# Two-block trunk: gated spatial mixing, then dilated attention with merged groups

A Trainium2 kernel in Tile, and a series of changes to it. Each change is traced through the code, then its result is given.

Every input projection is a `Chunk` of seven Winograd products, and each product multiplies operands cut into a high and a low part, as `split` does, with three matmuls per pair accumulated in PSUM. The first block makes `v`, `u` and `z`, mixes `v` over tokens and adds the projected result to `x`; the second makes V, Q and K for three dilation groups in each of four `q`, runs attention in `Unit`s and merges the groups. In the second block `pipeline` prepares weights three tasks ahead, and `drive` counts the yields of the products in `now[0]` and, as `credit` allows, lets `step_side` place attention work between the matmuls. Inside `tc.manual_schedule` the PE keeps the order in which the code writes its work, while the other engines may reorder ready work. Buffers are slots shared by tag, such as "qk", "u", "V" and "wlo", and once all slots of a tag are taken a new tile waits until every reader of an older tile of its tag is done.

## The kernel

This version passes the check below. Parts that the changes do not touch are left out, as marked.

~~~python
from collections import deque
from contextlib import ExitStack
from itertools import chain
import concourse.bass as bass
import concourse.tile as tile
from concourse import mybir
from concourse._compat import with_exitstack
from concourse.masks import make_identity
F32 = mybir.dt.float32
F32R = mybir.dt.float32r
AF = mybir.ActivationFunctionType
ALU = mybir.AluOpType
P = 128
T = 1024
D = 1024
NT = T // P
NK = D // P
GW = 2048
NG = 8
HD = 64
RATE = 0.125
WAIT = 20
SOON = 300
SLOW = 4
RATE2 = 1.0
RATE3 = 0.16
RMS_EPS = 1e-6
LN_EPS = 1e-5
@with_exitstack
def trunk_kernel(
# ... lines 31 to 41 left out
    woa: bass.AP,
    wb: bass.AP,
    wob: bass.AP,
    cosd: bass.AP,
# ... lines 46 to 49 left out
):
    nc = tc.nc
    const = ctx.enter_context(tc.tile_pool(name="const", bufs=1))
    hpool = ctx.enter_context(tc.tile_pool(name="hpool", bufs=1))
    wp = ctx.enter_context(tc.tile_pool(name="wp", bufs=1))
    dram = ctx.enter_context(tc.tile_pool(name="dram", bufs=1, space=bass.MemoryType.DRAM))
    ps = ctx.enter_context(tc.tile_pool(name="ps", bufs=1, space=bass.MemoryType.PSUM))
    ident = const.tile([P, P], F32, name="ident")
    make_identity(nc, ident)
    nhalf = const.tile([P, 8], F32, name="nhalf")
    nc.vector.memset(nhalf, -0.5)
    x1d = dram.tile([T, D], F32, name="x1d")
    vd = [dram.tile([T, 256], F32, name=f"vd{g}") for g in range(NG)]
    yad = [dram.tile([P, T], F32, name=f"yad{c}") for c in range(16)]
    ybd = [dram.tile([P, T], F32, name=f"ybd{c}") for c in range(6)]
    od = [[[dram.tile([P, T], F32, name=f"od{q}_{pr}_{g}") for g in range(3)] for pr in range(2)] for q in range(4)]
    sd = [[dram.tile([T, 12], F32, name=f"sd{q}_{pr}") for pr in range(2)] for q in range(4)]
    wd = [[dram.tile([3, 2, T], F32, name=f"wd{q}_{pr}") for pr in range(2)] for q in range(4)]
    PSB = {"mm": 3, "s": 2, "t": 2, "o": 1}
    def psum(tag, shape, name):
        return ps.tile(shape, F32, tag=tag, bufs=PSB[tag], name=name)
    def mm3(pso, l_hi, l_lo, r_hi, r_lo, start, stop, chained=False):
        nc.tensor.matmul(out=pso, lhsT=l_hi, rhs=r_hi, start=start, stop=False, skip_group_check=chained)
        nc.tensor.matmul(out=pso, lhsT=l_hi, rhs=r_lo, start=False, stop=False, skip_group_check=chained)
        nc.tensor.matmul(out=pso, lhsT=l_lo, rhs=r_hi, start=False, stop=stop, skip_group_check=chained)
    def add(out, a, b, eng=None):
        (eng or nc.vector).tensor_tensor(out=out, in0=a, in1=b, op=ALU.add)
    def sub(out, a, b, eng=None):
        (eng or nc.vector).tensor_tensor(out=out, in0=a, in1=b, op=ALU.subtract)
    def mul(out, a, b, eng=None):
        (eng or nc.vector).tensor_tensor(out=out, in0=a, in1=b, op=ALU.mult)
    def split(hi, lo, src, lo_eng=None):
        nc.scalar.copy(out=hi, in_=src)
        sub(lo, src, hi.bitcast(F32), lo_eng)
    def rstd_of(pool, sq, name, given=None):
        ms = pool.tile([P, 1], F32, tag="ms", name=f"ms_{name}", bufs=4) if pool else given[:, 0:1]
        add(ms, sq[:, 0:1], sq[:, 1:2])
        nc.vector.tensor_scalar(out=ms, in0=ms, scalar1=1.0 / D, scalar2=RMS_EPS, op0=ALU.mult, op1=ALU.add)
        r = pool.tile([P, 1], F32, tag="rstd", name=f"rstd_{name}", bufs=4) if pool else given[:, 1:2]
        nc.gpsimd.tensor_tensor(out=r, in0=ms, in1=nhalf[:, 0:1], op=ALU.pow)
        return r
    def squares(pool, sq, dh, src, name, junk=None):
        if junk is None:
            junk = pool.tile([P, 512], F32, tag="junk", bufs=1, name=f"jk_{name}_{dh}")
        nc.scalar.activation(out=junk, in_=src, func=AF.Square, accum_out=sq[:, dh:dh + 1])
    def new_ops(name, which=range(1, 8), ops=None):
        his, los = ops or ({}, {})
        for i in which:
            his[i] = hpool.tile([P, 4, 512], F32R, tag=f"ohi{i}", name=f"{name}_hi{i}")
            los[i] = hpool.tile([P, 4, 512], F32R, tag=f"olo{i}", name=f"{name}_lo{i}")
        return his, los
    flip = [0]
    def put_op(ops, i, a, t, name):
        flip[0] ^= 1
        pt = psum("s" if flip[0] else "t", [P, 4, P], f"pt_{name}_{i}")
        for j in range(4):
            nc.tensor.transpose(out=pt[:, j, :], in_=a[:, j * P:(j + 1) * P], identity=ident)
        split(ops[0][i][:, :, t * P:(t + 1) * P], ops[1][i][:, :, t * P:(t + 1) * P], pt)
    def put_top(ops, h0, t, name):
        put_op(ops, 1, h0[:, 0:512], t, name)
        put_op(ops, 2, h0[:, 512:1024], t, name)
    def put_rest(pool, ops, h0, h1, t, name, first):
        a11, a12, a21, a22 = h0[:, 0:512], h0[:, 512:1024], h1[:, 0:512], h1[:, 512:1024]
        s1 = pool.tile([P, 512], F32, tag="sums", bufs=2, name=f"sums_{name}")
        add(s1, a21, a22)
        sub(a21, a11, a21, first)
        sub(a11, s1, a11, nc.gpsimd)
        sub(a12, a12, a11, nc.gpsimd)
        for i, a in ((4, a22), (5, s1), (7, a21), (6, a11), (3, a12)):
            put_op(ops, i, a, t, name)
    HALVES = (slice(0, 512), slice(512, 1024))
    def norm_rows(pool, h, xt, gb, name):
        sq = pool.tile([P, 2], F32, tag="sqn", name=f"sqn_{name}", bufs=4)
        for dh in range(2):
            squares(pool, sq, dh, xt[:, HALVES[dh]], name)
        r = rstd_of(pool, sq, name)
        for hs_ in HALVES:
            nc.vector.scalar_tensor_tensor(out=h[:, hs_], in0=xt[:, hs_], scalar=r, in1=gb[:, hs_], op0=ALU.mult, op1=ALU.mult)
    def wtile(pool, tag, shape, dt, name):
        return pool.tile(shape, dt, tag=tag, bufs=WBUF[id(pool)][tag], name=name)
    WBUF = {id(wp): {"wraw": 5, "wt": 3, "whi": 4, "wlo": 4}}
    class Right:
        def __init__(self, pool, src, shape, name):
            self.pool, self.src, self.shape, self.name = pool, src, shape, name
            self.b, self.raws, self.ops = {}, {}, {}
        def load(self):
            for j in (0, 2, 1, 3):
                self.b[j] = wtile(self.pool, "wraw", self.shape, F32, f"wb{j}_{self.name}")
                nc.sync.dma_start(out=self.b[j], in_=self.src(j))
        def only(self, i):
            j = {1: 0, 2: 2}[i]
            self.raws = {i: wtile(self.pool, "wraw", self.shape, F32, f"we{j}_{self.name}")}
            nc.sync.dma_start(out=self.raws[i], in_=self.src(j))
            self.get(i)
        def sums(self):
            b11, b12, b21, b22 = (self.b[j] for j in range(4))
            t1, t2, t4 = (wtile(self.pool, "wt", self.shape, F32, f"wt{j}_{self.name}") for j in (1, 2, 4))
            sub(t1, b12, b11, nc.gpsimd)
            sub(t2, b22, t1, nc.gpsimd)
            sub(b12, b22, b12, nc.gpsimd)
            sub(t4, b21, t2, nc.gpsimd)
            self.raws = {1: b11, 6: t2, 2: b21, 7: b12, 5: t1, 4: t4, 3: b22}
        def get(self, i):
            hi = wtile(self.pool, "whi", self.shape, F32R, f"whi{i}_{self.name}")
            lo = wtile(self.pool, "wlo", self.shape, F32R, f"wlo{i}_{self.name}")
            split(hi, lo, self.raws[i])
            self.ops[i] = (hi, lo)
    class Chunk:
        def __init__(self, name, tags, new, rights, product, consume, out=lambda th, ct: None, done=None, hooks=None):
            self.name, self.tags, self.new, self.rights = name, tags, new, rights
            self.product, self.consume, self.out, self.done = product, consume, out, done
            self.hooks = hooks or {}
            self.J = range(len(tags) // 3)
            self.loaded, self.ready = False, set()
        def load(self):
            if not self.loaded:
                self.loaded = True
                for w in self.rights:
                    w.load()
                for w in self.rights:
                    w.sums()
        def early(self, i):
            self.ready.add(i)
            for w in self.rights:
                w.only(i)
        def prep(self, i):
            if i not in self.ready:
                self.load()
                self.ready.add(i)
                for w in self.rights:
                    w.get(i)
        def banks(self, n):
            k = len(self.J)
            return [psum(t, [P, 512], f"p{n}{j}_{self.name}") for j, t in enumerate(self.tags[n * k:n * k + k])]
        def news(self, nm):
            return [self.new(f"{nm}_{j}_{self.name}") for j in self.J]
        def each(self, f, *lists):
            for j in self.J:
                f(*(x[j] for x in lists))
        def copied(self, nm, p):
            c = self.news(nm)
            self.each(lambda o, a: nc.scalar.copy(out=o, in_=a), c, p)
            return c
        def run(self, i):
            if i == 1:
                self.pb = self.banks(0)
            elif i == 2:
                self.pa = self.banks(1)
            elif i == 5:
                self.pc = self.banks(2)
            p = self.pa if i == 2 else self.pc if i in (5, 3) else self.pb
            yield from self.product(self, i, p, i in (1, 2, 5))
            if i == 1:
                self.s1 = self.copied("s1", p)
            elif i == 2:
                c = self.out(0, 0) or self.s1
                self.each(add, c, p, self.s1)
                self.consume(0, 0, c)
            elif i == 6:
                self.x1 = self.copied("x1", p)
            elif i == 7:
                x2 = self.copied("x2", p)
                c = self.out(1, 1) or x2
                self.each(add, c, self.pc, x2)
                self.consume(1, 1, c)
            elif i == 4:
                c = self.out(1, 0)
                if c:
                    self.each(lambda o, a: nc.scalar.copy(out=o, in_=a), c, p)
                self.consume(1, 0, c or p)
            elif i == 3:
                c = self.out(0, 1) or self.x1
                self.each(add, c, p, self.x1)
                self.consume(0, 1, c)
                if self.done:
                    self.done()
            if i in self.hooks:
                self.hooks[i]()
    def in_turn(chunks, early=False, banks=5):
        out, n = [], 0
        if early:
            a, b = chunks[:2]
            out = [(a, 1), (a, 2), (b, 1), (b, 2), (a, 6), (a, 5), (a, 7), (b, 6), (a, 4)]
            out += [(a, 3), (b, 5), (b, 7)] if banks == 3 else [(b, 5), (a, 3), (b, 7)]
            n = 2
        for c, last in zip(chunks[n:], [chunks[n - 1] if n else None, *chunks[n:]]):
            if banks == 3:
                out += [(c, 1), (last, 4), (last, 3), (c, 6), (c, 2), (c, 5), (c, 7)]
            else:
                out += [(c, 1), (last, 4), (c, 2), (last, 3), (c, 6), (c, 5), (c, 7)]
        out += [(chunks[-1], 4), (chunks[-1], 3)]
        return [(c, i) for c, i in out if c]
    def pipeline(tasks, ahead, then=()):
        full = [*tasks, *then]
        at = 0
        for n, (c, i) in enumerate(tasks):
            while at < min(len(full), n + ahead + 1):
                full[at][0].prep(full[at][1])
                at += 1
            for d, _ in full[at:at + 2]:
                d.load()
            yield from c.run(i)
    def proj_t(src, ops, new, name, consume, tags=("mm",) * 3, **more):
        w = Right(wp, lambda j: src[:, j], [P, 4, P], name)
        def product(chunk, i, pp, first):
            whi, wlo = w.ops[i]
            for k in range(4):
                mm3(pp[0], whi[:, k, :], wlo[:, k, :], ops[0][i][:, k, :], ops[1][i][:, k, :], first and k == 0, k == 3, True)
                yield
        if "out" in more:
            out = more.pop("out")
            more["out"] = lambda th, ct: [out(th, ct)]
        return Chunk(name, tags, new, [w], product, lambda th, ct, a: consume(th, ct, a[0]), **more)
    def run(gen):
        for _ in gen:
            pass
    actx = ExitStack()
    stp = actx.enter_context(tc.tile_pool(name="stp", bufs=1, reuse_waits="tile"))
    stats = stp.tile([P, NT, NG, 6], F32, name="stats")
    mv = stp.tile([P, NT, 2], F32, name="mv")
    lrs = stp.tile([P, NT], F32, name="lrs")
    lms = stp.tile([P, NT], F32, name="lms")
    aops = new_ops("a", (1, 2))
    with ExitStack() as vctx:
        vp = vctx.enter_context(tc.tile_pool(name="vp", bufs=1, reuse_waits="tile"))
        WBUF[id(vp)] = {"wraw": 4, "wt": 3, "whi": 3, "wlo": 3}
        sp = vctx.enter_context(tc.tile_pool(name="sp", bufs=1, reuse_waits="tile"))
        gb = sp.tile([P, D], F32, name="gb")
        row = {}
        a11 = sp.tile([P, 4, 512], F32, name="a11")
        def stand_in(tag, name):
            return hpool.tile([P, 4, 512], F32, tag=tag, name=name)
# ... lines 282 to 284 left out
        def newv(n):
            return vp.tile([P, 512], F32, tag="vu", bufs=11, name=f"v_{n}")
        def fast(out, a, b, op):
            nc.vector.scalar_tensor_tensor(out=out, in0=a, scalar=1.0, in1=b, op0=ALU.mult, op1=op)
        def load_row(t):
            row[t] = sp.tile([P, D], F32, tag="row", bufs=4, name=f"row{t}")
            nc.sync.dma_start(out=row[t], in_=x[t * P:(t + 1) * P, :])
        def norm_row(t):
            sq = sp.tile([P, 2], F32, tag="sq", bufs=4, name=f"sqa_{t}")
            junk = squared[:, t % 2 * 2:t % 2 * 2 + 2, :].rearrange("p a b -> p (a b)")
            nc.scalar.activation(out=junk, in_=row[t], func=AF.Square, accum_out=sq[:, 0:1])
            nc.vector.tensor_scalar(out=sq[:, 0:1], in0=sq[:, 0:1], scalar1=1.0 / D, scalar2=RMS_EPS, op0=ALU.mult, op1=ALU.add)
            nc.gpsimd.tensor_tensor(out=sq[:, 1:2], in0=sq[:, 0:1], in1=nhalf[:, 0:1], op=ALU.pow)
            for hs_ in HALVES:
                nc.vector.scalar_tensor_tensor(out=row[t][:, hs_], in0=row[t][:, hs_], scalar=sq[:, 1:2], in1=gb[:, hs_], op0=ALU.mult, op1=ALU.mult)
        def turn_row(t):
            th, ts = t // 4, slice(t % 4 * P, t % 4 * P + P)
            for ch in range(2):
                pt = psum("t", [P, 4, P], f"pta_{t}_{ch}")
                for j in range(4):
                    nc.tensor.transpose(out=pt[:, j, :], in_=row[t][:, (4 * ch + j) * P:(4 * ch + j + 1) * P], identity=ident)
                if th == 0:
                    hi, lo = (aops[n][1 + ch][:, :, ts] for n in range(2))
                    nc.scalar.copy(out=hi, in_=pt)
                    fast(lo, pt, hi.bitcast(F32), ALU.subtract)
                nc.scalar.copy(out=kept[th][ch][:, :, ts], in_=pt)
        def put(i, src, eng=None):
            new_ops("a", (i,), aops)
            for j in range(4):
                hi, lo = aops[0][i][:, j, :], aops[1][i][:, j, :]
                nc.scalar.copy(out=hi, in_=src[:, j, :])
                if eng:
                    sub(lo, src[:, j, :], hi.bitcast(F32), eng)
                else:
                    fast(lo, src[:, j, :], hi.bitcast(F32), ALU.subtract)
        def v_weights(cv):
            return [Right(pool, lambda j, kh=kh: wv[cv, kh, :, j], [P, 2, 256], f"v{cv}{kh}") for kh, pool in enumerate((wp, vp))]
        def v_chunk(cv):
            wk = v_weights(cv)
            def product(chunk, i, pp, first):
                for j in range(2):
                    for jj in range(2):
                        ts = slice((2 * j + jj) * P, (2 * j + jj + 1) * P)
                        for k in range(4):
                            whi, wlo = wk[k // 2].ops[i]
                            mm3(pp[j][:, jj * 256:jj * 256 + 256], aops[0][i][:, k, ts], aops[1][i][:, k, ts], whi[:, k % 2, :], wlo[:, k % 2, :], first and jj == k == 0, k == 3, True)
                return ()
            def consume(th, nh, aps):
                g = 2 * cv + nh
                for j in range(2):
                    o = newv(f"c10_{j}_v{cv}") if (th, nh) == (1, 0) else aps[j]
                    nc.scalar.activation(out=o, in_=aps[j], func=AF.Gelu)
                    for jj in range(2):
                        t = 4 * th + 2 * j + jj
                        nc.vector.bn_stats(out=stats[:, t, g, :], in_=o[:, jj * 256:jj * 256 + 256])
                    r0 = (4 * th + 2 * j) * P
                    nc.sync.dma_start(out=vd[g][r0:r0 + 2 * P, :].rearrange("(b p) c -> p b c", p=P), in_=o.rearrange("p (b c) -> p b c", c=256))
# ... lines 342 to 366 left out
        def each(op, out, l, r):
            for j in range(4):
                fast(out[:, j, :], l[:, j, :], r[:, j, :], op)
# ... lines 370 to 391 left out
    yp = actx.enter_context(tc.tile_pool(name="yp", bufs=1, reuse_waits="tile"))
    with ExitStack() as uctx:
        ap = uctx.enter_context(tc.tile_pool(name="ap", bufs=1, reuse_waits="tile"))
        def newa(n):
            return ap.tile([P, 512], F32, tag="u", bufs=13, name=f"a_{n}")
        AT = ("mm", "t", "mm")
        def uz_chunks(g):
            us, got = {}, {}
            def fetch():
                v = ap.tile([P, NT, 256], F32, tag="v", bufs=2, name=f"v{g}")
                nc.sync.dma_start(out=v, in_=vd[g].rearrange("(b p) c -> p b c", p=P))
                lgb = ap.tile([P, 256], F32, tag="lgb", bufs=2, name=f"lgb{g}")
                lbb = ap.tile([P, 256], F32, tag="lbb", bufs=2, name=f"lbb{g}")
                nc.sync.dma_start(out=lgb, in_=lng[g].partition_broadcast(P))
                nc.sync.dma_start(out=lbb, in_=lnb[g].partition_broadcast(P))
                ws = ap.tile([P, P], F32, tag="ws", bufs=2, name=f"ws{g}")
                nc.sync.dma_start(out=ws, in_=wst[g])
                nc.gpsimd.affine_select(out=ws, in_=ws, pattern=[[1, P]], compare_op=ALU.is_ge, fill=0.0, base=0, channel_multiplier=-1)
                bb = ap.tile([P, P], F32, tag="bb", bufs=2, name=f"bb{g}")
                nc.sync.dma_start(out=bb, in_=bsp[g].partition_broadcast(P))
                got.update(v=v, lgb=lgb, lbb=lbb, ws=ws, bb=bb)
            def normalise():
                v = got["v"]
                for t in range(NT):
                    nc.vector.tensor_scalar(out=v[:, t, :], in0=v[:, t, :], scalar1=mv[:, t, 0:1], scalar2=lrs[:, t:t + 1], op0=ALU.subtract, op1=ALU.mult)
                mul(v, v, got["lgb"].unsqueeze(1).broadcast_to([P, NT, 256]))
                add(v, v, got["lbb"].unsqueeze(1).broadcast_to([P, NT, 256]))
            def u_out(th, ct, c):
                o = newa(f"u10_{g}") if (th, ct) == (1, 0) else c
                nc.scalar.activation(out=o, in_=c, func=AF.Gelu)
                us[th, ct] = o
            def z_out(th, ct, c):
                v, ws, bb = got["v"], got["ws"], got["bb"]
                sz = newa(f"z10_{g}") if (th, ct) == (1, 0) else c
                nc.scalar.activation(out=sz, in_=c, func=AF.Silu)
                psv = psum("s", [P, 4, P], f"psv_{g}_{ct}_{th}")
                for j in range(4):
                    nc.tensor.matmul(out=psv[:, j, :], lhsT=v[:, 4 * th + j, ct * P:ct * P + P], rhs=ws, start=True, stop=True)
                sv = newa(f"sv_{g}_{ct}_{th}")
                add(sv.rearrange("p (n t) -> p n t", t=P), psv, bb.unsqueeze(1).broadcast_to([P, 4, P]))
                mul(sz, sz, us[th, ct], nc.gpsimd)
                mul(sv, sv, sz)
                nc.sync.dma_start(out=yad[2 * g + ct][:, th * 512:th * 512 + 512], in_=sv)
# ... lines 435 to 439 left out
    WK = 9
    bops = new_ops("b")
    with ExitStack() as octx:
        op = octx.enter_context(tc.tile_pool(name="op", bufs=1, reuse_waits="tile"))
        gpb = op.tile([P, D], F32, name="gpb")
        nc.sync.dma_start(out=gpb, in_=gpost[0].partition_broadcast(P))
        g1b = op.tile([P, D], F32, name="g1b")
# ... lines 447 to 449 left out
        def wout_unit(tiles, dh):
            nm = f"{dh}_{tiles[0]}_{len(tiles)}"
            ds_ = slice(dh * 512, dh * 512 + 512)
            h0, h1 = tiles[0] // 4, tiles[-1] // 4 + 1
            nt = len(tiles) // (h1 - h0)
            po = {}
            for t in tiles:
                turn[0] = (turn[0] + 1) % 4
                po[t] = psum("mm" if turn[0] else "o", [P, 512], f"po_{dh}_{t}")
                if t not in yts:
                    yts[t] = op.tile([P, D], F32, tag="wk", bufs=WK, name=f"yt_{t}")
                    sq2[t] = op.tile([P, 2], F32, tag="sq2", bufs=8, name=f"sq2_{t}")
            for c in range(16):
                wr = wtile(wp, "wraw", [P, 512], F32, f"wr_{nm}_{c}")
                nc.sync.dma_start(out=wr, in_=woa[c, dh])
                oh = wtile(wp, "whi", [P, 512], F32R, f"oh_{nm}_{c}")
                ol = wtile(wp, "wlo", [P, 512], F32R, f"ol_{nm}_{c}")
                split(oh, ol, wr)
                yr = yp.tile([P, h1 - h0, nt, P], F32, tag="yr", bufs=4, name=f"yr_{nm}_{c}")
                t0 = tiles[0] % 4 * P
                nc.sync.dma_start(out=yr.rearrange("p h n t -> p h (n t)"), in_=yad[c].rearrange("p (h t) -> p h t", h=2)[:, h0:h1, t0:t0 + nt * P])
                yh = yp.tile([P, len(tiles), P], F32R, tag="yh", bufs=3, name=f"yh_{nm}_{c}")
                yl = yp.tile([P, len(tiles), P], F32R, tag="yl", bufs=3, name=f"yl_{nm}_{c}")
                split(yh, yl, yr.rearrange("p h n t -> p (h n) t"))
                for n, t in enumerate(tiles):
                    mm3(po[t], yh[:, n, :], yl[:, n, :], oh, ol, c == 0, c == 15)
            for t in tiles:
                squares(op, sq2[t], dh, po[t], f"o{t}")
                mul(yts[t][:, ds_], po[t], gpb[:, ds_])
        def post(t):
            r = rstd_of(op, sq2[t], f"pa_{t}")
            xt = op.tile([P, D], F32, tag="wk", bufs=WK, name=f"xr_{t}")
            nc.sync.dma_start(out=xt, in_=x[t * P:(t + 1) * P, :])
            for hs_ in HALVES:
                nc.vector.scalar_tensor_tensor(out=xt[:, hs_], in0=yts[t][:, hs_], scalar=r, in1=xt[:, hs_], op0=ALU.mult, op1=ALU.add)
            nc.sync.dma_start(out=x1d[t * P:(t + 1) * P, :], in_=xt)
            norm_rows(op, yts[t], xt, g1b, f"b{t}")
            hs[t] = yts[t]
            if t < 4:
                put_top(bops, hs[t], t, f"b{t}")
            else:
                put_rest(op, bops, hs[t - 4], hs[t], t - 4, f"b{t - 4}", nc.vector)
        wout_unit((0, 1, 4, 5), 0)
        wout_unit((0, 1, 4, 5), 1)
        for t in (0, 4, 1, 5):
            post(t)
        wout_unit((2, 3, 6, 7), 0)
        wout_unit((2, 3), 1)
# ... lines 498 to 504 left out
    bp = bctx.enter_context(tc.tile_pool(name="bp", bufs=1, reuse_waits="tile"))
    def toks(a, g, b0, nb):
        if g == 0:
            return a[:, b0 * P:(b0 + nb) * P]
        if g == 1:
            n = b0 % 2
            return a.rearrange("p (l r) -> p r l", r=4)[:, b0 // 2, n * P:(n + nb) * P]
        return a.rearrange("p (l r) -> p r l", r=8)[:, b0, :]
    RUNS = (1, 4, 8)
    def by_token(a, g):
        return a if g == 0 else a.rearrange("p (l r) -> p r l", r=RUNS[g])
    def by_block(a, g):
        return a if g == 0 else a.rearrange("p (r l) -> p r l", r=RUNS[g])
    def block(a, g, b, prev=0):
        if g == 0:
            return a[:, (b - prev) * P:(b + 1) * P].rearrange("p (n l) -> p n l", l=P)
        if g == 1:
            return a.rearrange("p (n r l) -> p r n l", n=2, r=4)[:, b // 2, b % 2 - prev:b % 2 + 1, :]
        return a.rearrange("p (b n l) -> p b n l", b=8, n=1)[:, b]
    def half_of(a, g, th):
        if g == 2:
            return a.rearrange("p (b n l) -> p n b l", b=8, n=2)[:, th]
        return by_block(a[:, th * 512:th * 512 + 512], g)
    cos_t = bp.tile([P, T], F32, name="cos_t")
    sin_t = bp.tile([P, T], F32, name="sin_t")
    mask = bp.tile([P, 256], F32, name="mask")
    mask2 = bp.tile([P, P], F32, name="mask2")
    nc.sync.dma_start(out=cos_t, in_=cosd)
    nc.sync.dma_start(out=sin_t, in_=sind)
    nc.sync.dma_start(out=mask, in_=maskd)
    nc.sync.dma_start(out=mask2, in_=mask2d)
    def newb(n):
        return bp.tile([P, 512], F32, tag="u", bufs=8, name=f"b_{n}")
    def qk_tile(n):
        return bp.tile([P, T], F32, tag="qk", bufs=6, name=n)
    def v_tile(n):
        return bp.tile([P, D], F32, tag="V", bufs=2, name=n)
    VS, QK, SZ, TURN = {}, {}, {}, {}
    YL = {}
    def v_chunk(q, g):
        vts = {}
        def out(th, ct):
            if ct not in vts:
                vts[ct] = qk_tile(f"vt_{q}_{g}_{ct}")
            return vts[ct][:, th * 512:th * 512 + 512]
        def turned(pr):
            V = v_tile(f"V_{q}_{g}_{pr}").rearrange("p (b h d) -> p b h d", b=8, h=2)
            for b4 in range(2):
                pt = psum("t", [P, 4, P], f"pvt_{q}_{g}_{pr}_{b4}")
                for j in range(4):
                    nc.tensor.transpose(out=pt[:, j, :], in_=toks(vts[pr], g, 4 * b4 + j, 1), identity=ident)
                nc.scalar.copy(out=V[:, 4 * b4:4 * b4 + 4].rearrange("p j h d -> p j (h d)"), in_=pt)
            VS[q, g, pr] = V
            yield
        def done():
            TURN[q, g] = turned(1)
            later(turned(0), 4)
        return proj_t(wb[q * 10 + g * 3], bops, newb, f"bv{q}{g}", lambda th, ct, o: None, out=out, done=done)
    def qk_chunk(q, g, pr):
        nm = f"{q}_{g}_{pr}"
        got = {}
        def qk_out(th, xy, a):
            ts = slice(th * 512, th * 512 + 512)
            c = newb(f"c{xy}{th}_{nm}")
            mul(by_block(c, g), by_token(a, g), by_token(cos_t[:, ts], g))
            s_ = newb(f"s10_{nm}") if (th, xy) == (1, 0) else a
            mul(s_, a, sin_t[:, ts])
            got[th, xy] = (c, s_)
            if (th, 1 - xy) not in got:
                return
            if not QK.get((q, g, pr)):
                QK[q, g, pr] = (qk_tile(f"Q_{nm}"), qk_tile(f"K_{nm}"))
            Qt, Kt = QK[q, g, pr]
            xc, xs = got[th, 0]
            yc, ys = got[th, 1]
            sub(by_block(xc, g), by_block(xc, g), by_token(ys, g))
            add(by_block(yc, g), by_block(yc, g), by_token(xs, g))
            for i, (dst, o) in enumerate(((Qt, 0), (Qt, 64), (Kt, 0), (Kt, 64))):
                nc.sync.dma_start(out=half_of(dst[o:o + 32, :], g, th), in_=by_block(xc[32 * i:32 * i + 32, :], g))
                nc.sync.dma_start(out=half_of(dst[o + 32:o + 64, :], g, th), in_=by_block(yc[32 * i:32 * i + 32, :], g))
        def done():
            later(lambda: attention(q, g, pr), WAIT)
            if (q, g, pr) == (3, 2, 1):
                rate[0] = RATE3
        return proj_t(wb[q * 10 + g * 3 + 1 + pr], bops, newb, f"bqk{nm}", qk_out, done=done)
    def z_chunk(q):
        def z_out(th, ct, c):
            o = newb(f"z10_{q}") if (th, ct) == (1, 0) else c
            nc.scalar.activation(out=o, in_=c, func=AF.Silu)
            if q == 3:
                SZ[q, th, ct] = o
                return
            while (q, ct, th) not in merged:
                step_slow()
            y, kept = newb(f"y_{q}_{ct}_{th}"), ybd[2 * q + ct][:, HALVES[th]]
            nc.sync.dma_start(out=y, in_=kept)
            mul(o, o, y, nc.gpsimd)
            nc.sync.dma_start(out=kept, in_=o)
        return proj_t(wb[q * 10 + 9], bops, newb, f"bz{q}", z_out, hooks={2: lambda: prep(0), 7: lambda: prep(1)} if q == 3 else None)
    merged, through = set(), set()
    slow = deque()
    class Unit:
        def __init__(self, att, u):
            self.q, self.g, self.pr, self.st = att
            self.n = 4 if self.g == 2 else 2
            self.b, self.last = self.n * u, self.n * u + self.n == 8
            self.nm = f"{self.q}_{self.g}_{self.pr}_{u}"
            self.lone = self.g == 2
            if self.lone:
                self.use = [[j] for j in range(4)]
            else:
                self.use = [[2 * j + kk for kk in range(0 if self.prev(self.b + j) else 1, 2)] for j in range(2)]
            self.first = self.use[0][0]
        def prev(self, b):
            return (self.g == 0 and b > 0) or (self.g == 1 and b % 2 == 1)
        def scores(self):
            Qt, Kt = QK[self.q, self.g, self.pr]
            pss = [psum("s", [P, 512], f"s_{self.nm}_{hh}") for hh in range(2)]
            for j, use in enumerate(self.use):
                b, cs = self.b + j, slice(use[0] * P, use[-1] * P + P)
                for hh in range(2):
# ... lines 626 to 629 left out
            self.S = [bp.tile([P, 512], F32, tag="St", bufs=2, name=f"St_{self.nm}_{hh}") for hh in range(2)]
            with tc.high_priority(SOON):
                for j, use in enumerate(self.use):
                    cs = slice(use[0] * P, use[-1] * P + P)
                    mk = mask2 if self.lone else mask[:, use[0] % 2 * P:256]
                    for hh in range(2):
                        m, z = (self.st[:, self.b + j, hh, i:i + 1] for i in range(2))
                        nc.vector.tensor_tensor_reduce(
                            out=self.S[hh][:, cs], in0=pss[hh][:, cs], in1=mk, scale=-0.125, scalar=3.0e38,
                            op0=ALU.add, op1=ALU.min, accum_out=m)
# ... lines 640 to 653 left out
        def transp(self):
            self.PT = bp.tile([P, 2, 4, P], F32, tag="PT", bufs=2, name=f"PT_{self.nm}")
            pT = [psum("t", [P, 4, P], f"pT_{self.nm}_{hh}") for hh in range(2)]
            for hh in range(2):
                for use in self.use:
                    for k in use:
                        nc.tensor.transpose(out=pT[hh][:, k, :], in_=self.S[hh][:, k * P:k * P + P], identity=ident)
                with tc.high_priority(SOON):
                    nc.scalar.copy(out=self.PT[:, hh, self.first:], in_=pT[hh][:, self.first:])
        def values(self):
# ... lines 664 to 676 left out
            oT = bp.tile([P, 512], F32, tag="oT", bufs=1, name=f"oT_{self.nm}")[:, 0:w]
# ... lines 678 to 684 left out
    def attention(q, g, pr):
        st = bp.tile([P, 8, 2, 2], F32, tag="st", bufs=2, name=f"st_{q}_{g}_{pr}")
        units = [Unit((q, g, pr, st), u) for u in range(2 if g == 2 else 4)]
        return units[:2] + [TURN.pop((q, g))] + units[2:] if pr == 0 else units
    going = [None, None]
    def attend(unit):
        if going[0]:
            going[0].transp()
        if going[1]:
            going[1].values()
        if unit:
            unit.scores()
        going[:] = [unit, going[0]]
    def merge(q, pr, last=False):
# ... lines 699 to 704 left out
        mg = bp.tile([P, 8, 12], F32, tag="mg", bufs=1, name=f"mg_{nm}")
# ... lines 706 to 710 left out
        e = bp.tile([P, 3, 2, 8], F32, tag="e", bufs=1, name=f"e_{nm}")
        eg = [e[:, g].rearrange("p h b -> p b h") for g in range(3)]
        nc.vector.tensor_tensor(out=eg[1], in0=nmx[:, :, 0], in1=nmx[:, :, 1], op=ALU.min)
        nc.vector.tensor_tensor(out=eg[0], in0=eg[1], in1=nmx[:, :, 2], op=ALU.min)
        for g in (2, 1, 0):
            sub(eg[g], eg[0], nmx[:, :, g])
        nc.scalar.activation(out=e, in_=e, func=AF.Exp)
        for g in range(3):
# ... lines 719 to 721 left out
        add(total, total, sm[:, :, 2])
        nc.vector.reciprocal(out=total, in_=total)
        for g in range(3):
            mul(eg[g], eg[g], total)
# ... lines 726 to 732 left out
        wT = bp.tile([P, 512], F32, tag="oT", bufs=1, name=f"wTs_{nm}")[0:48, 0:P]
        nc.scalar.copy(out=wT, in_=wt_[0:48, :])
        nc.sync.dma_start(out=wd[q][pr].rearrange("g h (b i) -> (g h b) i", i=P), in_=wT)
        yield
        def load(th, g):
            o = bp.tile([P, 512], F32, tag="mo", bufs=2, name=f"mo_{nm}_{th}_{g}")
            w = bp.tile([P, 512], F32, tag="mw", bufs=1, name=f"mw_{nm}_{th}_{g}")
            src = od[q][pr][g]
            if g == 0:
                nc.sync.dma_start(out=o, in_=src[:, HALVES[th]])
            elif g == 1:
                nc.sync.dma_start(out=o.rearrange("p (r i) -> p r i", r=4), in_=src.rearrange("p (r n i) -> n p r i", r=4, n=2)[th])
            else:
                nc.sync.dma_start(out=o.rearrange("p (b i) -> p b i", b=8), in_=src.rearrange("p (b n i) -> n p b i", b=8, n=2)[th])
            for h in range(2):
                nc.sync.dma_start(out=w[64 * h:64 * h + 64, :], in_=wd[q][pr][g, h, HALVES[th]].partition_broadcast(64))
            return o, w
        def weighted(g, ow):
            o, w = ow
            wv_ = w.rearrange("p (i r) -> p i r", r=RUNS[g])
            mul(wv_, o.rearrange("p (r i) -> p i r", r=RUNS[g]), wv_)
            return w
        if last:
            def whole(tag):
                return bp.tile([P, D], F32, tag=tag, bufs=2, name=f"mw_{tag}_{nm}")
            wide = [whole("V"), None, cos_t] if pr == 0 else [sin_t, whole("PT"), whole("PT")]
            ws_ = [[w[:, hs_] for hs_ in HALVES] if w is not None else
                   [bp.tile([P, 512], F32, tag="mo", bufs=2, name=f"mwh_{nm}_{th}") for th in range(2)] for w in wide]
            def spread(g, h, cols, tile_, hs_):
                nc.sync.dma_start(out=tile_[64 * h:64 * h + 64, cols], in_=wd[q][pr][g, h, hs_].partition_broadcast(64))
# ... lines 763 to 791 left out
            yield
            add(acc, acc, weighted(2, ow2))
            nc.sync.dma_start(out=ybd[c][:, HALVES[th]], in_=acc)
            merged.add((q, pr, th))
            yield
    side = deque()
    credit, rate = [0.5], [RATE]
    now = [0]
    def later(work, wait=0):
        side.append((now[0] + wait, work))
    def step_side(force=False):
        while side:
            at, work = side[0]
            if at > now[0] and not force:
                return False
            if isinstance(work, Unit):
# ... lines 808 to 813 left out
                continue
            try:
                next(work)
                return True
            except StopIteration:
                side.popleft()
        if (force or rate[0] != RATE) and any(going):
            attend(None)
            return True
        return False
    def step_slow():
        while slow:
            try:
                next(slow[0])
                return
            except StopIteration:
                slow.popleft()
    def drive(gen):
        for _ in gen:
            now[0] += 1
            if now[0] % SLOW == 0:
                step_slow()
            credit[0] = min(credit[0] + rate[0], 2.0)
            if credit[0] >= 1.0:
                credit[0] -= 1.0
                step_side()
    htags = [f"o{w}{i}" for i in (6, 2, 5, 7, 4, 3) for w in ("hi", "lo")]
    WO = []
    def wo_tile(c, his, los):
        WO.append((his, los))
        for dh in range(2):
            wr = wtile(wp, "wraw", [P, 512], F32, f"bwr_{c}_{dh}")
            nc.sync.dma_start(out=wr, in_=wob[c, dh])
            split(his[dh], los[dh], wr)
    def prep(c):
        YL[c] = hpool.tile([P, 2, T], F32R, tag=htags[2 * c], name=f"yl{c}")
        w = hpool.tile([P, 2, D], F32R, tag=htags[2 * c + 1], name=f"wo{c}")
        wo_tile(c, *([w[:, i, hs_] for hs_ in HALVES] for i in range(2)))
        for th in range(2):
            yr = wtile(wp, "wt", [P, 512], F32, f"byr_{c}_{th}")
            nc.sync.dma_start(out=yr, in_=ybd[c][:, HALVES[th]])
            split(YL[c][:, 0, HALVES[th]], YL[c][:, 1, HALVES[th]], yr, nc.gpsimd)
    chunks = []
    for q in range(4):
        for g in range(3):
            chunks += [v_chunk(q, g), qk_chunk(q, g, 0), qk_chunk(q, g, 1)]
            if 0 < q < 3 and g == 1:
                chunks.append(z_chunk(q - 1))
    chunks += [z_chunk(2), z_chunk(3)]
    tasks = in_turn(chunks, True, 3)
    run(pipeline(tasks[:4], 3, tasks[4:]))
    with tc.manual_schedule(engines={mybir.EngineType.PE}):
        drive(pipeline(tasks[4:], 3))
    for c in (6, 7):
        YL[c] = hpool.tile([P, 2, T], F32R, tag=("ohi1", "olo1")[c - 6], name=f"yl{c}")
    while slow:
        step_slow()
    part = [(t, dh) for t in range(NT) for dh in range(2)]
    PO = {}
    def out_mm(t, dh, cs, tag):
        if (t, dh) not in PO:
            PO[t, dh] = psum(tag, [P, 512], f"bpo_{t}_{dh}")
        tsl = slice(t * P, (t + 1) * P)
        for c in cs:
            mm3(PO[t, dh], YL[c][:, 0, tsl], YL[c][:, 1, tsl], WO[c][0][dh], WO[c][1][dh], c == 0, c == 7)
    def fill():
        for c in range(6):
            if c < 4:
                prep(c + 2)
            for n in range(3):
                out_mm(*part[n], [c], "mm")
                yield
        while step_side(True):
            pass
        for c in (6, 7):
            wo_tile(c, *([wtile(wp, t_, [P, 512], F32R, f"{t_}o{c}{dh}") for dh in range(2)] for t_ in ("whi", "wlo")))
        for n, tag in ((3, "s"), (4, "s"), (5, "o"), (6, "t"), (7, "t")):
            for c in range(6):
                out_mm(*part[n], [c], tag)
                yield
    def ending():
        m = merge(3, 0, True)
        while step_side(True):
            if (3, 2, 0) in through:
                next(m, None)
            yield
        yield from m
        yield from merge(3, 1, True)
# ... lines 902 to 906 left out
    gqb = [bp.tile([P, 2, 256], F32, tag="St", bufs=2, name=f"gqb{dh}").rearrange("p a b -> p (a b)") for dh in range(2)]
    for dh in range(2):
        nc.sync.dma_start(out=gqb[dh], in_=gpost[1, HALVES[dh]].partition_broadcast(P))
    small = bp.tile([P, NT, 4], F32, tag="mg", bufs=1, name="small")
    for t in range(NT):
# ... lines 912 to 916 left out
        for dh in range(2):
            out_mm(t, dh, range(6 if (t, dh) in PO else 0, 8), "mm")
            squares(bp, sq, dh, PO[t, dh], f"bo{t}", bp.tile([P, 512], F32, tag="mo", bufs=2, name=f"jk_{t}_{dh}"))
# ... lines 920 to 925 left out
def _consts(np):
    inv = (1.0 / (np.float32(10000.0) ** (np.arange(0, HD, 2, dtype=np.float32) / np.float32(HD)))).astype(np.float32)
    ang = (np.arange(T, dtype=np.float32)[:, None] * inv[None, :]).astype(np.float32)
    cos = np.ascontiguousarray(np.tile(np.cos(ang).astype(np.float32).T, (4, 1)))
    sin = np.ascontiguousarray(np.tile(np.sin(ang).astype(np.float32).T, (4, 1)))
# ... lines 931 to 938 left out
def kernel(x, norm_pre, norm_post, a_w_in, a_ln_g, a_ln_b, a_w_s, a_b_s, a_w_out, b_w_in, b_w_out):
# ... lines 940 to 944 left out
    def blocks(w, n):
        return w.reshape(2, 4, P, 2, n).transpose(2, 0, 3, 1, 4).reshape(P, 4, 4, n)
# ... lines 947 to 988 left out
    for name, a in ins:
        arrays[f"in_{name}_dram"] = a
        args.append(nc.dram_tensor(f"in_{name}_dram", a.shape, mybir.dt.from_np(a.dtype), kind="ExternalInput").ap())
    args.append(nc.dram_tensor("out_0_dram", (T, D), F32, kind="ExternalOutput").ap())
# ... lines 993 to 997 left out
~~~

## The check

Each version is built for the chip and then run in the instruction-level simulator with its race detector on. The run must end, and the outputs must be finite and agree with the reference within bounds. A version can fail by a data race (a PSUM bank conflict among them), a semaphore race, a deadlock, NaN or inf, wrong values, a read of memory that it has not written, or a refusal by the build. The simulator fills memory that was never written with NaN and refuses most reads of bytes that still belong to an earlier tile. Tile gives a tile its slot at its first write; tiles of one tag take their slots in the order in which the code first writes them, while other ready work may be reordered; a deadlock over slots is found when the kernel is built.

## Change 1, to the kernel above

~~~diff
--- before.py
+++ after.py
@@ -19,7 +19,7 @@
 NG = 8
 HD = 64
 RATE = 0.125
-WAIT = 20
+WAIT = 16
 SOON = 300
 SLOW = 4
 RATE2 = 1.0
@@ -108,15 +108,17 @@
     def put_top(ops, h0, t, name):
         put_op(ops, 1, h0[:, 0:512], t, name)
         put_op(ops, 2, h0[:, 512:1024], t, name)
-    def put_rest(pool, ops, h0, h1, t, name, first):
+    def put_rest(pool, ops, h0, h1, t, name):
         a11, a12, a21, a22 = h0[:, 0:512], h0[:, 512:1024], h1[:, 0:512], h1[:, 512:1024]
         s1 = pool.tile([P, 512], F32, tag="sums", bufs=2, name=f"sums_{name}")
         add(s1, a21, a22)
-        sub(a21, a11, a21, first)
-        sub(a11, s1, a11, nc.gpsimd)
+        put_op(ops, 5, s1, t, name)
+        sub(a21, a11, a21)
+        sub(a11, s1, a11)
+        for i, a in ((6, a11), (7, a21), (4, a22)):
+            put_op(ops, i, a, t, name)
         sub(a12, a12, a11, nc.gpsimd)
-        for i, a in ((4, a22), (5, s1), (7, a21), (6, a11), (3, a12)):
-            put_op(ops, i, a, t, name)
+        put_op(ops, 3, a12, t, name)
     HALVES = (slice(0, 512), slice(512, 1024))
     def norm_rows(pool, h, xt, gb, name):
         sq = pool.tile([P, 2], F32, tag="sqn", name=f"sqn_{name}", bufs=4)
@@ -228,10 +230,10 @@
     def in_turn(chunks, early=False, banks=5):
         out, n = [], 0
         if early:
-            a, b = chunks[:2]
-            out = [(a, 1), (a, 2), (b, 1), (b, 2), (a, 6), (a, 5), (a, 7), (b, 6), (a, 4)]
-            out += [(a, 3), (b, 5), (b, 7)] if banks == 3 else [(b, 5), (a, 3), (b, 7)]
-            n = 2
+            a, b, c = chunks[:3]
+            out = [(d, i) for d in (a, b, c) for i in (1, 2)]
+            out += [(a, 5), (a, 6), (a, 7), (b, 6), (a, 4), (a, 3), (b, 5), (b, 7), (c, 6), (b, 4), (b, 3), (c, 5), (c, 7)]
+            n = 3
         for c, last in zip(chunks[n:], [chunks[n - 1] if n else None, *chunks[n:]]):
             if banks == 3:
                 out += [(c, 1), (last, 4), (last, 3), (c, 6), (c, 2), (c, 5), (c, 7)]
@@ -488,7 +490,7 @@
             if t < 4:
                 put_top(bops, hs[t], t, f"b{t}")
             else:
-                put_rest(op, bops, hs[t - 4], hs[t], t - 4, f"b{t - 4}", nc.vector)
+                put_rest(op, bops, hs[t - 4], hs[t], t - 4, f"b{t - 4}")
         wout_unit((0, 1, 4, 5), 0)
         wout_unit((0, 1, 4, 5), 1)
         for t in (0, 4, 1, 5):
@@ -534,9 +536,9 @@
     nc.sync.dma_start(out=mask, in_=maskd)
     nc.sync.dma_start(out=mask2, in_=mask2d)
     def newb(n):
-        return bp.tile([P, 512], F32, tag="u", bufs=8, name=f"b_{n}")
+        return bp.tile([P, 512], F32, tag="u", bufs=9, name=f"b_{n}")
     def qk_tile(n):
-        return bp.tile([P, T], F32, tag="qk", bufs=6, name=n)
+        return bp.tile([P, T], F32, tag="qk", bufs=5, name=n)
     def v_tile(n):
         return bp.tile([P, D], F32, tag="V", bufs=2, name=n)
     VS, QK, SZ, TURN = {}, {}, {}, {}
@@ -559,7 +561,7 @@
         def done():
             TURN[q, g] = turned(1)
             later(turned(0), 4)
-        return proj_t(wb[q * 10 + g * 3], bops, newb, f"bv{q}{g}", lambda th, ct, o: None, out=out, done=done)
+        return proj_t(wb[q * 10 + g * 3], bops, newb, f"bv{q}{g}", lambda th, ct, o: None, EARLY_TAGS["v"] if q == g == 0 else ("mm",) * 3, out=out, done=done)
     def qk_chunk(q, g, pr):
         nm = f"{q}_{g}_{pr}"
         got = {}
@@ -586,7 +588,7 @@
             later(lambda: attention(q, g, pr), WAIT)
             if (q, g, pr) == (3, 2, 1):
                 rate[0] = RATE3
-        return proj_t(wb[q * 10 + g * 3 + 1 + pr], bops, newb, f"bqk{nm}", qk_out, done=done)
+        return proj_t(wb[q * 10 + g * 3 + 1 + pr], bops, newb, f"bqk{nm}", qk_out, EARLY_TAGS["qk"] if q == g == 0 else ("mm",) * 3, done=done)
     def z_chunk(q):
         def z_out(th, ct, c):
             o = newb(f"z10_{q}") if (th, ct) == (1, 0) else c
@@ -601,6 +603,7 @@
             mul(o, o, y, nc.gpsimd)
             nc.sync.dma_start(out=kept, in_=o)
         return proj_t(wb[q * 10 + 9], bops, newb, f"bz{q}", z_out, hooks={2: lambda: prep(0), 7: lambda: prep(1)} if q == 3 else None)
+    EARLY_TAGS = {"v": ("mm", "o", "o"), "qk": ("mm", "o", "mm")}
     merged, through = set(), set()
     slow = deque()
     class Unit:
@@ -736,7 +739,7 @@
         yield
         def load(th, g):
             o = bp.tile([P, 512], F32, tag="mo", bufs=2, name=f"mo_{nm}_{th}_{g}")
-            w = bp.tile([P, 512], F32, tag="mw", bufs=1, name=f"mw_{nm}_{th}_{g}")
+            w = bp.tile([P, 512], F32, tag="mw", bufs=2, name=f"mw_{nm}_{th}_{g}")
             src = od[q][pr][g]
             if g == 0:
                 nc.sync.dma_start(out=o, in_=src[:, HALVES[th]])
@@ -795,7 +798,7 @@
             merged.add((q, pr, th))
             yield
     side = deque()
-    credit, rate = [0.5], [RATE]
+    credit, rate = [0.0], [RATE]
     now = [0]
     def later(work, wait=0):
         side.append((now[0] + wait, work))
@@ -861,9 +864,16 @@
                 chunks.append(z_chunk(q - 1))
     chunks += [z_chunk(2), z_chunk(3)]
     tasks = in_turn(chunks, True, 3)
-    run(pipeline(tasks[:4], 3, tasks[4:]))
+    for c, i in tasks[:4]:
+        c.early(i)
+    for n, (c, i) in enumerate(tasks[:6]):
+        run(c.run(i))
+        if n < 2:
+            tasks[n + 4][0].early(tasks[n + 4][1])
+        elif n < 4:
+            tasks[n + 4][0].prep(tasks[n + 4][1])
     with tc.manual_schedule(engines={mybir.EngineType.PE}):
-        drive(pipeline(tasks[4:], 3))
+        drive(pipeline(tasks[6:], 3))
     for c in (6, 7):
         YL[c] = hpool.tile([P, 2, T], F32R, tag=("ohi1", "olo1")[c - 6], name=f"yl{c}")
     while slow:
~~~

The change rebuilds the early schedule around three chunks with `EARLY_TAGS`, reorders `put_rest`, sets `WAIT` to 16 and starting `credit` to 0.0, and resizes `u`, `qk` and `mw`. Two things are to be checked: whether every reuse of the five `qk` slots follows its old tile's last PE reader in the manual order, and whether nine `u` slots carry the three early chunks through `qk_out`.

A product yields four times, so `now[0]` rises by four per task. From `credit` 0.0 at 0.125 a tick, `step_side` runs on every eighth tick. `qk_chunk(0, 0, 0)` ends product 3 at tick 44 and queues its attention for tick 60. One piece goes per call: units at 64 and 72, `TURN.pop((q, g))` at 80, units at 88 and 96. The fourth `scores` is the last use of that `Qt, Kt`.

`v_chunk(0, 1)` ends product 7 at tick 80, and the `add` behind it first writes the ct = 1 tile. The five `qk` slots hold Q and K of both pairs and the ct = 0 tile. The `add` reads `self.pc`, and product 3 accumulates there right after tick 88. Product 3 waits for the `add`, the `add` for a slot, the slot for `scores` at tick 96, which the manual order puts behind product 3.

At `(b, 4)` eight `u` tiles are live. `qk_out` adds two, and the second takes the slot of `ys`, whose last reader `sub` needs only the first. The `u` slots suffice; the `qk` circle stays closed.

Verdict: it deadlocks.

Result: the version deadlocked.

~~~text
DeadlockException: Deadlock detected!
Tile vt_0_1_1_8105 (needed by I-8106, InstTensorTensor from kernel.py::76) is waiting for a slot of tag 'qk' of pool 'bp' (bufs=5); all of that tag's slots are held by K_0_0_0_7800, K_0_0_1_7920, Q_0_0_0_7799, Q_0_0_1_7919, vt_0_1_0_8055.
Tile wb3_bqk0_1_1_8190 (needed by I-8191, InstDMACopy from kernel.py::140) is waiting for a slot of tag 'wraw' of pool 'wp' (bufs=5); all of that tag's slots are held by wb0_bqk0_1_1_8184, wb1_bqk0_1_0_7939, wb1_bqk0_1_1_8188, wb2_bqk0_1_1_8186, wb3_bqk0_1_0_7941.
Tile whi7_bqk0_1_0_8212 (needed by I-8214, InstTensorCopy from kernel.py::82) is waiting for a slot of tag 'whi' of pool 'wp' (bufs=4); all of that tag's slots are held by whi2_bqk0_1_0_8126, whi3_bv01_8074, whi5_bqk0_1_0_8180, whi6_bqk0_1_0_8107.
[cut]
~~~

## Change 2, to the kernel above

~~~diff
--- before.py
+++ after.py
@@ -19,7 +19,7 @@
 NG = 8
 HD = 64
 RATE = 0.125
-WAIT = 20
+WAIT = 16
 SOON = 300
 SLOW = 4
 RATE2 = 1.0
@@ -108,15 +108,17 @@
     def put_top(ops, h0, t, name):
         put_op(ops, 1, h0[:, 0:512], t, name)
         put_op(ops, 2, h0[:, 512:1024], t, name)
-    def put_rest(pool, ops, h0, h1, t, name, first):
+    def put_rest(pool, ops, h0, h1, t, name):
         a11, a12, a21, a22 = h0[:, 0:512], h0[:, 512:1024], h1[:, 0:512], h1[:, 512:1024]
         s1 = pool.tile([P, 512], F32, tag="sums", bufs=2, name=f"sums_{name}")
         add(s1, a21, a22)
-        sub(a21, a11, a21, first)
-        sub(a11, s1, a11, nc.gpsimd)
+        put_op(ops, 5, s1, t, name)
+        sub(a21, a11, a21)
+        sub(a11, s1, a11)
+        for i, a in ((6, a11), (7, a21), (4, a22)):
+            put_op(ops, i, a, t, name)
         sub(a12, a12, a11, nc.gpsimd)
-        for i, a in ((4, a22), (5, s1), (7, a21), (6, a11), (3, a12)):
-            put_op(ops, i, a, t, name)
+        put_op(ops, 3, a12, t, name)
     HALVES = (slice(0, 512), slice(512, 1024))
     def norm_rows(pool, h, xt, gb, name):
         sq = pool.tile([P, 2], F32, tag="sqn", name=f"sqn_{name}", bufs=4)
@@ -228,10 +230,10 @@
     def in_turn(chunks, early=False, banks=5):
         out, n = [], 0
         if early:
-            a, b = chunks[:2]
-            out = [(a, 1), (a, 2), (b, 1), (b, 2), (a, 6), (a, 5), (a, 7), (b, 6), (a, 4)]
-            out += [(a, 3), (b, 5), (b, 7)] if banks == 3 else [(b, 5), (a, 3), (b, 7)]
-            n = 2
+            a, b, c = chunks[:3]
+            out = [(d, i) for d in (a, b, c) for i in (1, 2)]
+            out += [(a, 5), (a, 6), (a, 7), (b, 6), (a, 4), (a, 3), (b, 5), (b, 7), (c, 6), (b, 4), (b, 3), (c, 5), (c, 7)]
+            n = 3
         for c, last in zip(chunks[n:], [chunks[n - 1] if n else None, *chunks[n:]]):
             if banks == 3:
                 out += [(c, 1), (last, 4), (last, 3), (c, 6), (c, 2), (c, 5), (c, 7)]
@@ -488,7 +490,7 @@
             if t < 4:
                 put_top(bops, hs[t], t, f"b{t}")
             else:
-                put_rest(op, bops, hs[t - 4], hs[t], t - 4, f"b{t - 4}", nc.vector)
+                put_rest(op, bops, hs[t - 4], hs[t], t - 4, f"b{t - 4}")
         wout_unit((0, 1, 4, 5), 0)
         wout_unit((0, 1, 4, 5), 1)
         for t in (0, 4, 1, 5):
@@ -534,9 +536,9 @@
     nc.sync.dma_start(out=mask, in_=maskd)
     nc.sync.dma_start(out=mask2, in_=mask2d)
     def newb(n):
-        return bp.tile([P, 512], F32, tag="u", bufs=8, name=f"b_{n}")
+        return bp.tile([P, 512], F32, tag="u", bufs=9, name=f"b_{n}")
     def qk_tile(n):
-        return bp.tile([P, T], F32, tag="qk", bufs=6, name=n)
+        return bp.tile([P, T], F32, tag="qk", bufs=5, name=n)
     def v_tile(n):
         return bp.tile([P, D], F32, tag="V", bufs=2, name=n)
     VS, QK, SZ, TURN = {}, {}, {}, {}
@@ -559,7 +561,7 @@
         def done():
             TURN[q, g] = turned(1)
             later(turned(0), 4)
-        return proj_t(wb[q * 10 + g * 3], bops, newb, f"bv{q}{g}", lambda th, ct, o: None, out=out, done=done)
+        return proj_t(wb[q * 10 + g * 3], bops, newb, f"bv{q}{g}", lambda th, ct, o: None, EARLY_TAGS["v"] if q == g == 0 else ("mm",) * 3, out=out, done=done)
     def qk_chunk(q, g, pr):
         nm = f"{q}_{g}_{pr}"
         got = {}
@@ -586,7 +588,7 @@
             later(lambda: attention(q, g, pr), WAIT)
             if (q, g, pr) == (3, 2, 1):
                 rate[0] = RATE3
-        return proj_t(wb[q * 10 + g * 3 + 1 + pr], bops, newb, f"bqk{nm}", qk_out, done=done)
+        return proj_t(wb[q * 10 + g * 3 + 1 + pr], bops, newb, f"bqk{nm}", qk_out, EARLY_TAGS["qk"] if q == g == 0 else ("mm",) * 3, done=done)
     def z_chunk(q):
         def z_out(th, ct, c):
             o = newb(f"z10_{q}") if (th, ct) == (1, 0) else c
@@ -601,6 +603,7 @@
             mul(o, o, y, nc.gpsimd)
             nc.sync.dma_start(out=kept, in_=o)
         return proj_t(wb[q * 10 + 9], bops, newb, f"bz{q}", z_out, hooks={2: lambda: prep(0), 7: lambda: prep(1)} if q == 3 else None)
+    EARLY_TAGS = {"v": ("mm", "o", "o"), "qk": ("mm", "o", "mm")}
     merged, through = set(), set()
     slow = deque()
     class Unit:
@@ -736,7 +739,7 @@
         yield
         def load(th, g):
             o = bp.tile([P, 512], F32, tag="mo", bufs=2, name=f"mo_{nm}_{th}_{g}")
-            w = bp.tile([P, 512], F32, tag="mw", bufs=1, name=f"mw_{nm}_{th}_{g}")
+            w = bp.tile([P, 512], F32, tag="mw", bufs=2, name=f"mw_{nm}_{th}_{g}")
             src = od[q][pr][g]
             if g == 0:
                 nc.sync.dma_start(out=o, in_=src[:, HALVES[th]])
@@ -861,9 +864,16 @@
                 chunks.append(z_chunk(q - 1))
     chunks += [z_chunk(2), z_chunk(3)]
     tasks = in_turn(chunks, True, 3)
-    run(pipeline(tasks[:4], 3, tasks[4:]))
+    for c, i in tasks[:4]:
+        c.early(i)
+    for n, (c, i) in enumerate(tasks[:6]):
+        run(c.run(i))
+        if n < 2:
+            tasks[n + 4][0].early(tasks[n + 4][1])
+        elif n < 4:
+            tasks[n + 4][0].prep(tasks[n + 4][1])
     with tc.manual_schedule(engines={mybir.EngineType.PE}):
-        drive(pipeline(tasks[4:], 3))
+        drive(pipeline(tasks[6:], 3))
     for c in (6, 7):
         YL[c] = hpool.tile([P, 2, T], F32R, tag=("ohi1", "olo1")[c - 6], name=f"yl{c}")
     while slow:
~~~

The change starts three chunks early with `EARLY_TAGS`, reorders `put_rest`, sets `WAIT` to 16, keeps starting `credit` at 0.5, and resizes `u`, `qk` and `mw`. Two things are to be checked: whether nine `u` slots cover the tiles the early chunks hold until `qk_out` releases them, and whether each new `qk` tile finds one of five slots released by PE work placed before it.

Before `(b, 4)` chunk b holds five `u` tiles (`s1`, `x1`, `x2` and two cosine products) and chunk c holds three. `qk_out(1, 0, ...)` adds its `c` as the ninth and `s10` as a tenth. The `sub` of `ys` from `xc` needs only `c` and `x2`. The vector engine is not in the manual order, so it can run first and free the slot of `x2` for `s10`. Nine slots carry the early chunks.

Each task is four ticks, and from `credit` 0.5 the calls of `step_side` fall on ticks 4, 12, 20 and so on. `qk_chunk(0, 0, 0)` queues its attention at tick 44 for tick 60. Its units go at 60 and 68, `TURN.pop((q, g))` at 76, the last two units at 84 and 92.

The `add` after product 7 of `v_chunk(0, 1)`, from tick 80, opens the ct = 1 tile. Four `qk` slots hold both Q and K pairs, and the fifth holds the ct = 0 tile. Product 3 starts after tick 88 and accumulates into `self.pc`, which that `add` must read first. The releasing `scores` at tick 92 stands behind product 3, so neither moves.

Verdict: it deadlocks.

Result: the version deadlocked.

~~~text
DeadlockException: Deadlock detected!
Tile vt_0_1_1_8105 (needed by I-8106, InstTensorTensor from kernel.py::76) is waiting for a slot of tag 'qk' of pool 'bp' (bufs=5); all of that tag's slots are held by K_0_0_0_7800, K_0_0_1_7937, Q_0_0_0_7799, Q_0_0_1_7936, vt_0_1_0_8055.
Tile wb3_bqk0_1_1_8190 (needed by I-8191, InstDMACopy from kernel.py::140) is waiting for a slot of tag 'wraw' of pool 'wp' (bufs=5); all of that tag's slots are held by wb0_bqk0_1_1_8184, wb1_bqk0_1_0_7956, wb1_bqk0_1_1_8188, wb2_bqk0_1_1_8186, wb3_bqk0_1_0_7958.
Tile whi7_bqk0_1_0_8252 (needed by I-8254, InstTensorCopy from kernel.py::82) is waiting for a slot of tag 'whi' of pool 'wp' (bufs=4); all of that tag's slots are held by whi2_bqk0_1_0_8163, whi3_bv01_8087, whi5_bqk0_1_0_8180, whi6_bqk0_1_0_8107.
[cut]
~~~

## Change 3, to the kernel above

~~~diff
--- before.py
+++ after.py
@@ -18,8 +18,8 @@
 GW = 2048
 NG = 8
 HD = 64
-RATE = 0.125
-WAIT = 20
+RATE = 0.13
+WAIT = 14
 SOON = 300
 SLOW = 4
 RATE2 = 1.0
@@ -534,9 +534,9 @@
     nc.sync.dma_start(out=mask, in_=maskd)
     nc.sync.dma_start(out=mask2, in_=mask2d)
     def newb(n):
-        return bp.tile([P, 512], F32, tag="u", bufs=8, name=f"b_{n}")
+        return bp.tile([P, 512], F32, tag="u", bufs=9, name=f"b_{n}")
     def qk_tile(n):
-        return bp.tile([P, T], F32, tag="qk", bufs=6, name=n)
+        return bp.tile([P, T], F32, tag="qk", bufs=5, name=n)
     def v_tile(n):
         return bp.tile([P, D], F32, tag="V", bufs=2, name=n)
     VS, QK, SZ, TURN = {}, {}, {}, {}
@@ -736,7 +736,7 @@
         yield
         def load(th, g):
             o = bp.tile([P, 512], F32, tag="mo", bufs=2, name=f"mo_{nm}_{th}_{g}")
-            w = bp.tile([P, 512], F32, tag="mw", bufs=1, name=f"mw_{nm}_{th}_{g}")
+            w = bp.tile([P, 512], F32, tag="mw", bufs=2, name=f"mw_{nm}_{th}_{g}")
             src = od[q][pr][g]
             if g == 0:
                 nc.sync.dma_start(out=o, in_=src[:, HALVES[th]])
@@ -795,7 +795,7 @@
             merged.add((q, pr, th))
             yield
     side = deque()
-    credit, rate = [0.5], [RATE]
+    credit, rate = [0.75], [RATE]
     now = [0]
     def later(work, wait=0):
         side.append((now[0] + wait, work))
@@ -817,7 +817,7 @@
                 return True
             except StopIteration:
                 side.popleft()
-        if (force or rate[0] != RATE) and any(going):
+        if force and any(going):
             attend(None)
             return True
         return False
~~~

The change sets `RATE` to 0.13, `WAIT` to 14 and starting `credit` to 0.75, resizes `u`, `qk` and `mw`, and lets `step_side` flush `going` only when forced. Two things are to be checked: whether units left in `going` finish before `merge` reads their results, and whether five `qk` slots are each released by PE work that precedes the work waiting for them.

`attend` runs `transp` on `going[0]`, `values` on `going[1]`, then shifts. During `drive` the next attention's first two units therefore finish the two left over. With `side` empty, each `step_side(True)` calls `attend(None)`, and two such calls empty `going` before it returns False. `merge(3, 1, True)` starts only after `while step_side(True):` in `ending`, and `next(m, None)` only once `(3, 2, 0) in through`. Every unit is finished before its merge.

Each task is four ticks, and a call comes whenever 0.75 + 0.13 per tick reaches an integer. Attention (0, 0, 0) is queued at 44 for 58; its five pieces go at 64, 72, 79, 87 and 95. The `add` into the ct = 1 tile of `v_chunk(0, 1)` needs that slot before product 3 accumulates into `self.pc`, which starts after tick 96. Attention (0, 1, 0) ends its `scores` at 179, against a start after 180. For g = 0 of `q` 1, 2 and 3 the pairs are 341 and 348, 625 and 628, 902 and 908. Attention (3, 1, 0) ends at 987 against 992. A `z_chunk` adds 28 ticks elsewhere, and g = 2 has only two units.

Verdict: it passes the check.

Result: the version passed the check.

## Change 4, on top of change 3

~~~diff
--- before.py
+++ after.py
@@ -18,8 +18,8 @@
 GW = 2048
 NG = 8
 HD = 64
-RATE = 0.13
-WAIT = 14
+RATE = 0.125
+WAIT = 15
 SOON = 300
 SLOW = 4
 RATE2 = 1.0
@@ -795,7 +795,7 @@
             merged.add((q, pr, th))
             yield
     side = deque()
-    credit, rate = [0.75], [RATE]
+    credit, rate = [0.25], [RATE]
     now = [0]
     def later(work, wait=0):
         side.append((now[0] + wait, work))
@@ -817,7 +817,7 @@
                 return True
             except StopIteration:
                 side.popleft()
-        if force and any(going):
+        if (force or rate[0] != RATE) and any(going):
             attend(None)
             return True
         return False
~~~

The change returns `RATE` to 0.125, sets `WAIT` to 15 and starting `credit` to 0.25, and restores the unforced flush of `going` in `step_side`. Two things are to be checked: whether the side steps placed by this `credit` and `WAIT` release each of the five `qk` slots before PE work that depends on its reuse, and whether the flush keeps `scores`, `transp` and `values` in order for every unit.

Each task is four ticks, and from `credit` 0.25 the calls of `step_side` fall on ticks 6, 14, 22 and so on. Attention (0, 0, 0) places its last `scores` at 94, ahead of product 3 of `v_chunk(0, 1)` after tick 96. Attention (0, 0, 1) takes 102 to 126, and `turned(0)` takes 134. The call at 142 exhausts that generator and meets attention (0, 1, 0), queued at 128 for tick 143. `if at > now[0] and not force:` returns False and the credit is spent. Its pieces go at 150, 158, 166, 174 and 182.

`v_chunk(0, 2)` ends product 7 at tick 172, and its `add` opens the ct = 1 tile. Q and K of (0, 1, 0) and (0, 1, 1) and the ct = 0 tile fill five `qk` slots. Product 3 starts after tick 180 and must wait until that `add` has read `self.pc`. The `add` waits for the `scores` placed at 182, behind product 3 in the manual order.

`rate` starts as `[RATE]`, so the flush is not reached here, and `attend` keeps `scores`, `transp`, `values` in sequence. The `qk` circle alone stops the build.

Verdict: it deadlocks.

Result: the version deadlocked.

~~~text
DeadlockException: Deadlock detected!
Tile vt_0_2_1_8917 (needed by I-8918, InstTensorTensor from kernel.py::76) is waiting for a slot of tag 'qk' of pool 'bp' (bufs=5); all of that tag's slots are held by K_0_1_0_8472, K_0_1_1_8739, Q_0_1_0_8471, Q_0_1_1_8738, vt_0_2_0_8867.
Tile wb3_bqk0_2_1_9000 (needed by I-9001, InstDMACopy from kernel.py::138) is waiting for a slot of tag 'wraw' of pool 'wp' (bufs=5); all of that tag's slots are held by wb0_bqk0_2_1_8994, wb1_bqk0_2_0_8758, wb1_bqk0_2_1_8998, wb2_bqk0_2_1_8996, wb3_bqk0_2_0_8760.
Tile whi7_bqk0_2_0_9059 (needed by I-9061, InstTensorCopy from kernel.py::82) is waiting for a slot of tag 'whi' of pool 'wp' (bufs=4); all of that tag's slots are held by whi2_bqk0_2_0_8973, whi3_bv02_8899, whi5_bqk0_2_0_8990, whi6_bqk0_2_0_8919.
[cut]
~~~

## Change 5, on top of change 3

~~~diff
--- before.py
+++ after.py
@@ -18,7 +18,7 @@
 GW = 2048
 NG = 8
 HD = 64
-RATE = 0.13
+RATE = 0.125
 WAIT = 14
 SOON = 300
 SLOW = 4
@@ -795,7 +795,7 @@
             merged.add((q, pr, th))
             yield
     side = deque()
-    credit, rate = [0.75], [RATE]
+    credit, rate = [0.5], [RATE]
     now = [0]
     def later(work, wait=0):
         side.append((now[0] + wait, work))
@@ -817,7 +817,7 @@
                 return True
             except StopIteration:
                 side.popleft()
-        if force and any(going):
+        if (force or rate[0] != RATE) and any(going):
             attend(None)
             return True
         return False
~~~

The change returns `RATE` to 0.125 and starting `credit` to 0.5, keeps `WAIT` at 14, and restores the unforced flush of `going` in `step_side`. Two things are to be checked: whether the two `V` slots are released by `values` before `turned` needs them again, and whether the last PE readers of each `qk` tile precede, in the manual order, the work that waits for its slot.

`attend` runs `values` on the unit two calls back. `turned(0)` of the next group is queued behind attention (q, g, 1), whose first two units complete the last unit of (q, g, 0). The next group's `TURN` piece stands after the first two units of that group's first attention, which complete the last unit of (q, g, 1). In ticks, the first `V` is done at 108 and reused at 132; the second is done at 156 and reused at 164. Two `V` slots suffice.

Calls fall on ticks 4, 12, 20 and so on, at most one piece each. Attention (0, 0, 0), queued at 44 for 58, runs at 60, 68, 76, 84 and 92. Product 3 of `v_chunk(0, 1)`, which needs the `add` into its ct = 1 tile done, starts after 96. Attention (0, 1, 0) ends its `scores` in the body of tick 180, and product 3 of `v_chunk(0, 2)` resumes only after that body. Attention (0, 2, 0), of two units, ends at 236 against 264. Attention (1, 0, 0) ends at 348 against 348 in the same way as (0, 1, 0). `q` 1 and 2, each with a `z_chunk`, last 280 ticks each, 35 calls exactly, so `q` 2 and 3 repeat this. Attention (3, 1, 0) ends at 988 against 992; (1, 1, 0) at 428 against 460.

Verdict: it passes the check.

Result: the version passed the check.

## Change 6, to the kernel above

~~~diff
--- before.py
+++ after.py
@@ -19,7 +19,7 @@
 NG = 8
 HD = 64
 RATE = 0.125
-WAIT = 20
+WAIT = 16
 SOON = 300
 SLOW = 4
 RATE2 = 1.0
@@ -127,7 +127,7 @@
             nc.vector.scalar_tensor_tensor(out=h[:, hs_], in0=xt[:, hs_], scalar=r, in1=gb[:, hs_], op0=ALU.mult, op1=ALU.mult)
     def wtile(pool, tag, shape, dt, name):
         return pool.tile(shape, dt, tag=tag, bufs=WBUF[id(pool)][tag], name=name)
-    WBUF = {id(wp): {"wraw": 5, "wt": 3, "whi": 4, "wlo": 4}}
+    WBUF = {id(wp): {"wraw": 5, "wt": 3, "whi": 4, "wlo": 3}}
     class Right:
         def __init__(self, pool, src, shape, name):
             self.pool, self.src, self.shape, self.name = pool, src, shape, name
@@ -534,7 +534,7 @@
     nc.sync.dma_start(out=mask, in_=maskd)
     nc.sync.dma_start(out=mask2, in_=mask2d)
     def newb(n):
-        return bp.tile([P, 512], F32, tag="u", bufs=8, name=f"b_{n}")
+        return bp.tile([P, 512], F32, tag="u", bufs=9, name=f"b_{n}")
     def qk_tile(n):
         return bp.tile([P, T], F32, tag="qk", bufs=6, name=n)
     def v_tile(n):
~~~

The change lowers `WAIT` to 16, cuts the `wlo` buffers of `wp` from four to three, and raises the `u` buffers from eight to nine. Two things are to be checked: whether `pipeline` with three tasks prepared ahead always gets a released `wlo` slot, and whether the `wlo` tiles that `wo_tile` writes for `c` 6 and 7 all get slots while `out_mm` still reads them.

`pipeline` calls `prep` up to task n + 3, and `get` takes one `whi` and one `wlo` tile for each. With three `wlo` slots, the `sub` that writes the low part for task n + 3 waits for the matmuls of task n. Those precede every matmul that reads the new tile, and `split` runs on engines outside the manual order. This place only delays.

In `fill`, `for c in (6, 7):` asks `wtile` for a `wlo` tile per dh, four in all: 60, 61, 70 and 71. The last loop runs `out_mm(t, dh, range(6 if (t, dh) in PO else 0, 8), "mm")` over `t` and dh, so each of the four is read for every `t` up to 7. The fourth, for c = 7 and dh = 1, needs one of the first three released, hence `out_mm` for t = 7.

Without it no dh = 1 group can finish. `PO[0, 1]` keeps one of three "mm" banks, which leaves at most two for t = 4 to 7, whose four dh = 1 groups would each stay open. The banks run out before `PO[7, 0]` opens, so no `wlo` slot comes free and the circle is closed.

Verdict: it deadlocks.

Result: the version deadlocked.

~~~text
DeadlockException: Deadlock detected!
Tile wloo71_18139 (needed by I-18147, InstTensorTensor from kernel.py::78) is waiting for a slot of tag 'wlo' of pool 'wp' (bufs=3); all of that tag's slots are held by wloo60_18126, wloo61_18127, wloo70_18138.
Tile bxr_6_18498 (needed by I-18499, InstDMACopy from kernel.py::914) is waiting for a slot of tag 'qk' of pool 'bp' (bufs=6); all of that tag's slots are held by bxr_0_18248, bxr_1_18277, bxr_2_18306, bxr_3_18335, bxr_4_18364, bxr_5_18431.
Tile bpo_4_1_18396 (needed by I-18397, InstMatmult from kernel.py::72) is waiting for a slot of tag 'mm' of pool 'ps' (bufs=3); all of that tag's slots are held by bpo_0_1_17914, bpo_1_0_17920, bpo_4_0_18368.
If the tiles on a line above must be live at the same time, raise bufs= for their tag or give some of them another tag.
[cut]
~~~
